# A change to a kernel

A Trainium2 kernel in Tile. Each change is traced through the code before it is run; then its result is given, and at the end why.

## The inputs

From the reference program:

~~~python
D_MODEL = 1024
BATCH = 1
SEQ = 2048
DEPTH = 1
HEAD_DIM = 128
MIX_WIDTH = D_MODEL
GDN_WIDTH = MIX_WIDTH // 2
RET_WIDTH = MIX_WIDTH - GDN_WIDTH
GDN_HEADS = GDN_WIDTH // HEAD_DIM
RET_HEADS = RET_WIDTH // HEAD_DIM
SHORT_CONV = 4
FFN_CONV = 3
D_FF = ((8 * D_MODEL // 3 + 255) // 256) * 256
CHUNK = 64
RET_ROPE_BASE = 10000.0
EPS = 1e-6
IN_SPLITS = (GDN_WIDTH, GDN_WIDTH, GDN_WIDTH, GDN_WIDTH, GDN_HEADS, GDN_HEADS,
             RET_WIDTH, RET_WIDTH, RET_WIDTH, RET_WIDTH)
IN_COLS = 4 * GDN_WIDTH + 2 * GDN_HEADS + 4 * RET_WIDTH
kernel_name = "hybrid_gdn_retention_convffn"
_drawn_inputs = setup_inputs
def setup_inputs(seed: int = 0) -> dict:
    key = jax.random.key(seed)
    ks = jax.random.split(key, 14)
    f32 = jnp.float32
    x = jax.random.normal(ks[0], (BATCH, SEQ, D_MODEL), f32)
    attn_norm_w = 1.0 + 0.02 * jax.random.normal(ks[1], (DEPTH, D_MODEL), f32)
    w_in = jax.random.normal(ks[2], (DEPTH, D_MODEL, IN_COLS), f32) * D_MODEL ** -0.5
    gdn_conv_w = jax.random.normal(ks[3], (DEPTH, SHORT_CONV, 3 * GDN_WIDTH), f32) * SHORT_CONV ** -0.5
    gdn_a_log = jnp.log(jax.random.uniform(ks[4], (DEPTH, GDN_HEADS), f32, minval=1.0, maxval=16.0))
    dt = jnp.exp(jax.random.uniform(ks[5], (DEPTH, GDN_HEADS), f32,
                                    minval=math.log(1e-3), maxval=math.log(1e-1)))
    gdn_dt_bias = dt + jnp.log(-jnp.expm1(-dt))
    gdn_norm_w = 1.0 + 0.02 * jax.random.normal(ks[6], (DEPTH, HEAD_DIM), f32)
    w_out = jax.random.normal(ks[7], (DEPTH, MIX_WIDTH, D_MODEL), f32) * MIX_WIDTH ** -0.5
    mlp_norm_w = 1.0 + 0.02 * jax.random.normal(ks[8], (DEPTH, D_MODEL), f32)
    w_up = jax.random.normal(ks[9], (DEPTH, D_MODEL, 2 * D_FF), f32) * D_MODEL ** -0.5
    mlp_conv_w = jax.random.normal(ks[10], (DEPTH, FFN_CONV, 2 * D_FF), f32) * FFN_CONV ** -0.5
    w_down = jax.random.normal(ks[11], (DEPTH, D_FF, D_MODEL), f32) * D_FF ** -0.5
    final_norm_w = 1.0 + 0.02 * jax.random.normal(ks[12], (D_MODEL,), f32)
    return {"x": x, "attn_norm_w": attn_norm_w, "w_in": w_in, "gdn_conv_w": gdn_conv_w,
            "gdn_a_log": gdn_a_log, "gdn_dt_bias": gdn_dt_bias, "gdn_norm_w": gdn_norm_w,
            "w_out": w_out, "mlp_norm_w": mlp_norm_w, "w_up": w_up, "mlp_conv_w": mlp_conv_w,
            "w_down": w_down, "final_norm_w": final_norm_w}
def setup_inputs(seed=0):
    import zlib
    import numpy as np
    out = dict(_drawn_inputs(seed))
    spreads = {}
    factors = {'gdn_norm_w': 6.926, 'mlp_norm_w': 4.467, 'final_norm_w': 2.89}
    for name, (base, spread) in spreads.items():
        noise = np.random.default_rng([zlib.crc32(name.encode()), seed]).standard_normal(out[name].shape)
        drawn = base * np.exp(spread * noise) if base else spread * noise
        out[name] = __import__('jax').numpy.asarray(drawn.astype(out[name].dtype))
    for name, factor in factors.items():
        out[name] = (out[name] * factor).astype(out[name].dtype)
    return out
~~~

## The kernel

This version passes the check below.

~~~python
from contextlib import ExitStack
import numpy as np
import concourse.bass as bass
import concourse.tile as tile
from concourse import mybir
from concourse._compat import with_exitstack
F32 = mybir.dt.float32
F32R = mybir.dt.float32r
AF = mybir.ActivationFunctionType
ALU = mybir.AluOpType
PSUM = bass.MemoryType.PSUM
ORDER = [("g1", 0), ("g1", 1), ("g2", 0), ("g1", 2), ("g2", 1), ("g1", 3), ("g2", 2), ("r1", 0), ("g2", 3),
         ("r2", 0), ("r1", 1), ("r2", 1)]
ALT0 = {"kd": "ah", "vp": "ah", "N": "al", "A": "al", "TT": "cc", "o": "cc"}
SUBE = "gpsimd"
NW = 6
LABEL = [None]
NRAW = 3
BUFS = {"ykq": 2, "acc": 2, "kd": 2, "vp": 2, "N": 2, "A": 2, "T": 1, "TT": 2, "Y": 1, "o": 2, "Nb": 1, "D": 1,
        "rot": 2, "mix": 4, "h": 4, "cc": 3, "ah": 4, "al": 4, "X": 2}
P = 128
S = 2048
D = 1024
KT = D // P
TB = 512
NB = S // TB
NT = TB // P
NH = 4
DFF = 2816
NF = DFF // P
EPS = 1e-6
GROUPS = [list(range(g, min(g + 4, NF))) for g in range(0, NF, 4)]
@with_exitstack
def hybrid_block(ctx, tc, x, w_kq, w_v, w_g, w_r, w_o, w_u, w_d, cols, rows, fnr, masks, rot, out):
    nc = tc.nc
    PE, ACT, DVE, POOL = nc.tensor, nc.scalar, nc.vector, nc.gpsimd
    SUB = getattr(nc, SUBE)
    cp = ctx.enter_context(tc.tile_pool(name="cp", bufs=1))
    wp = ctx.enter_context(tc.tile_pool(name="wp", bufs=2))
    ntp = ctx.enter_context(tc.tile_pool(name="ntp", bufs=2))
    ap_ = ctx.enter_context(tc.tile_pool(name="ap", bufs=2))
    sp = ctx.enter_context(tc.tile_pool(name="sp", bufs=2))
    psb = ctx.enter_context(tc.tile_pool(name="psb", bufs=4, space=PSUM))
    drp = ctx.enter_context(tc.tile_pool(name="drp", bufs=2, space=bass.MemoryType.DRAM))
    psm = ctx.enter_context(tc.tile_pool(name="psm", bufs=4, space=PSUM))
    NCOL = cols.shape[1]
    colt = cp.tile([P, NCOL], F32, name="colt")
    nc.sync.dma_start(colt, cols)
    o0 = 0
    n1w = colt[:, 0:8]
    n2w = colt[:, 8:16]
    gcw = colt[:, 16:64].rearrange("p (f t) -> p f t", t=4)
    mcw = colt[:, 64:64 + 132].rearrange("p (f t) -> p f t", t=3)
    gv127 = colt[:, 196:200]
    epsr = colt[:, 200:204]
    rowt = cp.tile([P, rows.shape[1]], F32, name="rowt")
    nc.sync.dma_start(rowt, rows)
    gnw = rowt[:, 0:128]
    alog = rowt[:, 128:132]
    dtb = rowt[:, 132:136]
    mk = cp.tile([P, 5, P], F32, name="mk")
    nc.sync.dma_start(mk, masks)
    ident = mk[:, 0, :]
    U = mk[:, 1, :]
    msk = {s: mk[:, 2 + i, :] for i, s in enumerate((32, 64))}
    eye4 = mk[:, 4, :].rearrange("p (c i) -> p c i", c=4)
    ones = cp.tile([P, P], F32, name="ones")
    POOL.memset(ones, 1.0)
    mhalf = cp.tile([P, 16], F32, name="mhalf")
    POOL.memset(mhalf, -0.5)
    phalf = cp.tile([P, 16], F32, name="phalf")
    POOL.memset(phalf, 0.5)
    eA = cp.tile([P, NH], F32, name="eA")
    ACT.activation(eA, alog, AF.Exp)
    ghalo = cp.tile([P, 12, 3], F32, name="ghalo")
    mhalo = cp.tile([P, 2 * NF, 2], F32, name="mhalo")
    Sst = [cp.tile([P, P], F32, name=f"S{h}") for h in range(NH)]
    Rst = [cp.tile([P, P], F32, name=f"R{h}") for h in range(NH)]
    for t in Sst + Rst:
        POOL.memset(t, 0.0)
    gamma = [1.0 - 2.0 ** (-5 - h) for h in range(NH)]
    WQ = 520
    def load_chunk(src):
        n = src.shape[1]
        step = WQ if n == 4 * WQ else 512
        qs = []
        for o in range(0, n, step):
            hi = wp.tile([P, WQ], F32R, tag="whi", name="whi", bufs=NW)
            lo = wp.tile([P, WQ], F32R, tag="wlo", name="wlo", bufs=NW)
            raw = wp.tile([P, WQ], F32, tag="wraw", name="wraw", bufs=NRAW)
            nc.sync.dma_start(raw[:, :step], src[:, o:o + step])
            ACT.activation(hi[:, :step], raw[:, :step], AF.Copy)
            DVE.tensor_tensor(lo[:, :step], raw[:, :step], hi[:, :step].bitcast(F32), op=ALU.subtract)
            qs.append((hi, lo))
        return qs
    def wcol(w, i, k):
        o = (k % 4) * P
        return tuple(t[:, o:o + P] for t in w[i * 2 + k // 4])
    def wrow(w, k, n):
        o = (k % 2) * n
        return tuple(t[:, o:o + n] for t in w[k // 2])
    def mm3(ps, pairs):
        n = len(pairs)
        for i, (ah, al, bh, bl) in enumerate(pairs):
            PE.matmul(ps, ah, bh, start=(i == 0), stop=False)
            PE.matmul(ps, ah, bl, start=False, stop=False)
            PE.matmul(ps, al, bh, start=False, stop=(i == n - 1))
    def al(tag, shape, dt=F32):
        return ap_.tile(shape, dt, tag=tag, name=tag, bufs=BUFS[tag])
    def bank(nm):
        return psb.tile([P, 512], F32, tag="bk", name=nm)
    def mbank(nm):
        return psm.tile([P, 512], F32, tag="mx", name=nm)
    def small(nm, n=16, bufs=2):
        return sp.tile([P, n], F32, tag=nm, name=nm, bufs=bufs)
    def norm_rstd(src, junk, nm):
        ss = small("ss" + nm, 1)
        ACT.activation(junk, src, AF.Square, accum_out=ss)
        DVE.tensor_scalar(ss, ss, 1.0 / D, EPS, op0=ALU.mult, op1=ALU.add)
        rs = small("rs" + nm, 1)
        POOL.tensor_tensor(rs, ss, mhalf[:, 0:1], op=ALU.pow)
        return rs
    def normT(get_src, wcol, nT, nm):
        xss = []
        for t in range(NT):
            src = get_src(t)
            xs = al("mix", [P, D], F32)
            rs = norm_rstd(src, xs, nm)
            DVE.tensor_scalar(xs, src, rs, None, op0=ALU.mult)
            xss.append(xs)
        for k in range(KT):
            ps = mbank("nps")
            for t in range(NT):
                PE.transpose(ps[:, t * P:(t + 1) * P], xss[t][:, k * P:(k + 1) * P], ident)
            ACT.activation(nT[:, 0, k, :], ps, AF.Copy, scale=wcol[:, k:k + 1])
            DVE.scalar_tensor_tensor(nT[:, 1, k, :], ps, wcol[:, k:k + 1], nT[:, 0, k, :].bitcast(F32),
                                     op0=ALU.mult, op1=ALU.subtract)
    def conv(ps, acc, wt, halo, first, ntap):
        ACT.activation(acc, ps, AF.Copy, scale=wt[:, ntap - 1:ntap])
        for s in range(1, ntap):
            w = wt[:, ntap - 1 - s:ntap - s]
            DVE.scalar_tensor_tensor(acc[:, s:], ps[:, :TB - s], w, acc[:, s:], op0=ALU.mult, op1=ALU.add)
        if not first:
            for s in range(1, ntap):
                w = wt[:, ntap - 1 - s:ntap - s]
                DVE.scalar_tensor_tensor(acc[:, :s], halo[:, ntap - 1 - s:], w, acc[:, :s],
                                         op0=ALU.mult, op1=ALU.add)
        DVE.tensor_copy(halo, ps[:, TB - (ntap - 1):])
    def A_items(b, st):
        items = []
        def gt(h, tag):
            if b == 0 and h is not None:
                if tag == "Nb":
                    return "ykq"
                if tag == "ykq":
                    return "h"
                if h % 2 and tag in ALT0:
                    return ALT0[tag]
            return tag
        def prologue(_):
            st["n1"] = ntp.tile([P, 2, KT, TB], F32R, tag="nT", name="n1T")
            def get(t):
                xt = al("ykq", [P, D], F32)
                nc.sync.dma_start(xt, x[b * TB + t * P: b * TB + (t + 1) * P, :])
                return xt
            normT(get, n1w, st["n1"], "n1")
            st["mix"] = [None] * 4
        items.append((None, prologue, 10))
        def tokmajor(w, ncol, evac):
            n1 = st["n1"]
            for t in range(NT):
                ps = bank("tok")
                mm3(ps[:, :ncol],
                    [(n1[:, 0, k, t * P:(t + 1) * P], n1[:, 1, k, t * P:(t + 1) * P])
                     + wrow(w, k, ncol) for k in range(KT)])
                evac(t, ps)
        def gates(g):
            def f(w):
                if g == 0:
                    st["ab"] = sp.tile([P, 2, NT, NH], F32, tag="ab", name="ab", bufs=1)
                mx = st["mix"][g] = al("mix", [P, NT, 256], F32)
                def evac(t, ps):
                    ACT.activation(mx[:, t, :], ps[:, :256], AF.Silu)
                    DVE.tensor_copy(st["ab"][:, g, t, :], ps[:, 256:260])
                tokmajor(w, 260, evac)
                POOL.tensor_tensor(mx.rearrange("p t (h d) -> p (t h) d", d=P),
                                   mx.rearrange("p t (h d) -> p (t h) d", d=P),
                                   gnw.unsqueeze(1).to_broadcast([P, NT * 2, P]), op=ALU.mult)
            return f
        for g in range(2):
            items.append((w_g[g], gates(g), 11))
        def decays(_):
            ab = st["ab"]
            a = ab[:, 0]
            bb = ab[:, 1].rearrange("p t h -> p (t h)")
            v3 = lambda t: t.rearrange("p (t h) -> p t h", h=NH)
            xa = small("xa", 16, 1)
            DVE.tensor_tensor(v3(xa), a, dtb.unsqueeze(1).to_broadcast([P, NT, NH]), op=ALU.add)
            ax = small("ax", 32, 1)
            ACT.activation(ax[:, :16], xa, AF.Abs)
            ACT.activation(ax[:, 16:], bb, AF.Abs)
            e = small("e", 32, 1)
            ACT.activation(e, ax, AF.Exp, scale=-1.0)
            t1 = small("t1", 32, 1)
            DVE.tensor_scalar(t1, e, 1.0, None, op0=ALU.add)
            ln = small("ln", 16, 1)
            ACT.activation(ln, t1[:, :16], AF.Ln)
            rt = small("rtt", 32, 1)
            DVE.reciprocal(rt, t1)
            cr = small("cr", 16, 1)
            DVE.scalar_tensor_tensor(cr, t1[:, :16], 1.0, e[:, :16], op0=ALU.subtract, op1=ALU.subtract)
            DVE.tensor_tensor(cr, cr, rt[:, :16], op=ALU.mult)
            DVE.tensor_tensor(ln, ln, cr, op=ALU.subtract)
            DVE.scalar_tensor_tensor(ln, xa, 0.0, ln, op0=ALU.max, op1=ALU.add)
            g = st["g"] = small("g")
            DVE.scalar_tensor_tensor(v3(g), v3(ln), -1.0, eA.unsqueeze(1).to_broadcast([P, NT, NH]),
                                     op0=ALU.mult, op1=ALU.mult)
            beta = st["beta"] = small("beta")
            DVE.scalar_tensor_tensor(beta, bb, 0.0, e[:, 16:], op0=ALU.is_ge, op1=ALU.max)
            DVE.tensor_tensor(beta, beta, rt[:, 16:], op=ALU.mult)
            ps = mbank("gps")
            PE.matmul(ps[:, 0:16], U, g, start=True, stop=True)
            PE.matmul(ps[:, 16:32], ones, g, start=True, stop=True)
            gc = small("gc", 32, 1)
            DVE.tensor_copy(gc, ps[:, :32])
            gd = small("gd", 16, 1)
            DVE.tensor_tensor(gd, gc[:, 16:], gc[:, :16], op=ALU.subtract)
            eg = st["eg"] = small("eg", 32)
            ACT.activation(eg, gc, AF.Exp)
            ed = st["ed"] = small("ed")
            ACT.activation(ed, gd, AF.Exp)
            neg = st["neg"] = small("neg")
            DVE.tensor_scalar(neg, eg[:, :16], -1.0, None, op0=ALU.mult)
            ps = mbank("gct")
            PE.transpose(ps[:16, :P], gc[:, :16], ident)
            gt = sp.tile([16, P], F32, tag="rt", name="gt")
            DVE.tensor_copy(gt, ps[:16, :P])
            gd_ = drp.tile([16, P], F32, tag="gdr", name="gdr")
            nc.sync.dma_start(gd_, gt)
            Dm = st["D"] = al("D", [P, 16, P], F32)
            nc.sync.dma_start(Dm.rearrange("p a b -> p (a b)"),
                              gd_.rearrange("a b -> (a b)").partition_broadcast(P))
            for c in range(NT):
                for h in range(NH):
                    j = c * NH + h
                    DVE.tensor_scalar(Dm[:, j, :], Dm[:, j, :], gc[:, j:j + 1], 0.0,
                                      op0=ALU.subtract, op1=ALU.min)
                q4 = Dm[:, c * NH:(c + 1) * NH]
                ACT.activation(q4, q4, AF.Exp)
                POOL.tensor_tensor(q4, q4, U.unsqueeze(1).to_broadcast([P, NH, P]), op=ALU.mult)
        items.append((None, decays, 5))
        def chmajor(w, i):
            n1 = st["n1"]
            ps = bank("chm")
            mm3(ps, [wcol(w, i, k) + (n1[:, 0, k, :], n1[:, 1, k, :]) for k in range(KT)])
            return ps
        def gdn_kq(h):
            def f(w):
                hd = st["hd", h] = {}
                ykq = hd["ykq"] = al(gt(h, "ykq"), [P, 2, TB], F32)
                ss = hd["ss"] = small("sskq", 8)
                pst = []
                for i in range(2):
                    ps = chmajor(w, i)
                    ci = (4 if i == 0 else 0) + h
                    acc = al("acc", [P, TB], F32)
                    conv(ps, acc, gcw[:, ci], ghalo[:, ci], b == 0, 4)
                    ACT.activation(ykq[:, i], acc, AF.Silu)
                    ps = mbank("kqtr")
                    pst.append(ps)
                    for c in range(NT):
                        PE.transpose(ps[:, c * P:(c + 1) * P], ykq[:, i, c * P:(c + 1) * P], ident)
                    for c in range(NT):
                        jk = sp.tile([P, P], F32, tag="rt", name="jk")
                        ACT.activation(jk, ps[:, c * P:(c + 1) * P], AF.Square,
                                       accum_out=ss[:, i * 4 + c:i * 4 + c + 1])
                DVE.tensor_scalar(ss, ss, EPS, None, op0=ALU.add)
                brk = hd["brk"] = small("brk", 4)
                nbrk = hd["nbrk"] = small("nbrk", 4)
                bh = st["beta"].rearrange("p (t h) -> p h t", h=NH)[:, h]
                DVE.reciprocal(brk, ss[:, :4])
                DVE.tensor_tensor(brk, brk, bh, op=ALU.mult)
                DVE.tensor_scalar(nbrk, brk, -1.0, None, op0=ALU.mult)
                sk = hd["sk"] = small("sk", 4)
                POOL.tensor_tensor(sk, ss[:, :4], phalf[:, :4], op=ALU.pow)
                ps = pst[0]
                kd = hd["kd"] = al(gt(h, "kd"), [P, TB], F32)
                for c in range(NT):
                    ACT.activation(kd[:, c * P:(c + 1) * P], ps[:, c * P:(c + 1) * P], AF.Copy,
                                   scale=st["ed"][:, c * NH + h:c * NH + h + 1])
                At = hd["A"] = al(gt(h, "A"), [P, TB], F32)
                Nt = hd["N"] = al(gt(h, "N"), [P, TB], F32)
                for cc in range(2):
                    ps = mbank("kk")
                    for c1 in range(2):
                        c = cc * 2 + c1
                        PE.matmul(ps[:, c1 * 256:(c1 + 1) * 256].rearrange("p (a t) -> p a t", a=2),
                                  ykq[:, 0, c * P:(c + 1) * P], ykq[:, :, c * P:(c + 1) * P],
                                  start=True, stop=True)
                    for c1 in range(2):
                        c = cc * 2 + c1
                        DVE.scalar_tensor_tensor(Nt[:, c * P:(c + 1) * P], ps[:, c1 * 256:c1 * 256 + P],
                                                 nbrk[:, c:c + 1], st["D"][:, c * NH + h, :],
                                                 op0=ALU.mult, op1=ALU.mult)
                        DVE.tensor_tensor(At[:, c * P:(c + 1) * P], ps[:, c1 * 256 + P:c1 * 256 + 256],
                                          st["D"][:, c * NH + h, :], op=ALU.mult)
            return f
        def gdn_v(h):
            def f(w):
                hd = st["hd", h]
                ps = chmajor(w, 0)
                acc = al("acc", [P, TB], F32)
                conv(ps, acc, gcw[:, 8 + h], ghalo[:, 8 + h], b == 0, 4)
                ACT.activation(acc, acc, AF.Silu)
                ps = mbank("vtr")
                for c in range(NT):
                    PE.transpose(ps[:, c * P:(c + 1) * P], acc[:, c * P:(c + 1) * P], ident)
                vp = hd["vp"] = al(gt(h, "vp"), [P, TB], F32)
                for c in range(NT):
                    ACT.activation(vp[:, c * P:(c + 1) * P], ps[:, c * P:(c + 1) * P], AF.Copy,
                                   scale=hd["sk"][:, c:c + 1])
            return f
        v4 = lambda t: t.rearrange("p (c d) -> p c d", d=P)
        bc4 = lambda m: m.unsqueeze(1).to_broadcast([P, NT, P])
        def gdn_base(h):
            def f(_):
                hd = st["hd", h]
                Nt = hd["N"]
                z1 = drp.tile([NT, 4, 32, 32], F32, tag="z1", name="z1")
                for k in range(4):
                    sl = slice(k * 32, (k + 1) * 32)
                    nc.sync.dma_start(z1[:, k].rearrange("c j i -> j c i"), v4(Nt)[sl, :, sl])
                Nb = al(gt(h, "Nb"), [P, 32, 32], F32)
                nc.sync.dma_start(Nb.rearrange("p j i -> p (j i)"),
                                  z1.rearrange("c k j i -> (c k) (j i)").unsqueeze(1).to_broadcast([16, 8, 1024]))
                XX = al("X", [P, 2 * P])
                X = XX[:, :P].rearrange("p (c i) -> p c i", c=4)
                tm = XX[:, P:2 * P].rearrange("p (c i) -> p c i", c=4)
                SUB.tensor_copy(X, eye4)
                for j in range(31):
                    n = 31 - j
                    SUB.tensor_tensor(tm[:, :, :n], Nb[:, j:j + 1, j + 1:].to_broadcast([P, 4, n]),
                                      X[:, :, j:j + 1].to_broadcast([P, 4, n]), op=ALU.mult)
                    SUB.tensor_tensor(X[:, :, j + 1:], X[:, :, j + 1:], tm[:, :, :n], op=ALU.add)
                z2 = drp.tile([NT, 4, 32, 32], F32, tag="z2", name="z2")
                nc.sync.dma_start(z2.rearrange("c k (g a) i -> (c k g) (a i)", g=8), X.rearrange("p c i -> p (c i)"))
                TT = hd["TT"] = al(gt(h, "TT"), [P, TB], F32)
                POOL.memset(TT, 0.0)
                for k in range(4):
                    sl = slice(k * 32, (k + 1) * 32)
                    nc.sync.dma_start(v4(TT)[sl, :, sl], z2[:, k].rearrange("c j i -> j c i"))
                T = hd["T"] = al("T", [P, TB])
                DVE.transpose(T, TT)
            return f
        def gdn_lvl(h, s):
            def f(_):
                hd = st["hd", h]
                Nt, T, TT = hd["N"], hd["T"], hd["TT"]
                ps = mbank("yps")
                for c in range(NT):
                    sl = slice(c * P, (c + 1) * P)
                    PE.matmul(ps[:, sl], Nt[:, sl], T[:, sl], start=True, stop=True)
                Y = al("Y", [P, TB], F32)
                DVE.tensor_tensor(v4(Y), v4(ps), bc4(msk[s]), op=ALU.mult)
                if s < 64:
                    ps1 = mbank("typs")
                    for c in range(NT):
                        sl = slice(c * P, (c + 1) * P)
                        PE.matmul(ps1[:, sl], TT[:, sl], Y[:, sl], start=True, stop=True)
                ps2 = mbank("ttps")
                for c in range(NT):
                    sl = slice(c * P, (c + 1) * P)
                    PE.matmul(ps2[:, sl], Y[:, sl], TT[:, sl], start=True, stop=True)
                if s < 64:
                    DVE.tensor_tensor(T, ps1, T, op=ALU.add)
                DVE.tensor_tensor(TT, ps2, TT, op=ALU.add)
            return f
        def gdn_rec(h, c):
            def f(_):
                hd = st["hd", h]
                j = c * NH + h
                sl = slice(c * P, (c + 1) * P)
                if c == 0:
                    hd["o"] = al(gt(h, "o"), [P, TB], F32)
                    hd["so"] = small("so", 4)
                o, ykq, vp = hd["o"], hd["ykq"], hd["vp"]
                ps = mbank("ks")
                PE.matmul(ps[:, :P], ykq[:, 0, sl], Sst[h], start=True, stop=True)
                PE.matmul(ps[:, P:2 * P], ykq[:, 1, sl], Sst[h], start=True, stop=True)
                DVE.scalar_tensor_tensor(vp[:, sl], ps[:, :P], st["neg"][:, j:j + 1], vp[:, sl],
                                         op0=ALU.mult, op1=ALU.add)
                ACT.activation(o[:, sl], ps[:, P:2 * P], AF.Copy, scale=st["eg"][:, j:j + 1])
                ps = mbank("wps")
                PE.matmul(ps[:, :P], hd["TT"][:, sl], vp[:, sl], start=True, stop=True)
                u = sp.tile([P, P], F32, tag="u", name="u")
                DVE.tensor_scalar(u, ps[:, :P], hd["brk"][:, c:c + 1], None, op0=ALU.mult)
                ps = mbank("sps")
                PE.matmul(ps[:, :P], hd["kd"][:, sl], u, start=True, stop=True)
                DVE.scalar_tensor_tensor(Sst[h], Sst[h], st["eg"][:, 16 + j:17 + j], ps[:, :P],
                                         op0=ALU.mult, op1=ALU.add)
                ps = mbank("ops")
                PE.matmul(ps[:, :P], hd["A"][:, sl], u, start=True, stop=True)
                DVE.tensor_tensor(o[:, sl], ps[:, :P], o[:, sl], op=ALU.add)
                jk = sp.tile([P, P], F32, tag="rt", name="jk")
                ACT.activation(jk, o[:, sl], AF.Square, accum_out=hd["so"][:, c:c + 1])
            return f
        def gdn_fin(h):
            def f(_):
                hd = st["hd", h]
                so = hd["so"]
                qe = small("qe", 4)
                DVE.tensor_scalar(qe, hd["ss"][:, 4:8], P * EPS, None, op0=ALU.mult)
                DVE.scalar_tensor_tensor(so, so, 1.0 / P, qe, op0=ALU.mult, op1=ALU.add)
                fr = small("fr", 4)
                POOL.tensor_tensor(fr, so, mhalf[:, :4], op=ALU.pow)
                mx = st["mix"][h // 2]
                hs = slice((h % 2) * P, (h % 2 + 1) * P)
                for c in range(NT):
                    DVE.scalar_tensor_tensor(mx[:, c, hs], hd["o"][:, c * P:(c + 1) * P], fr[:, c:c + 1],
                                             mx[:, c, hs], op0=ALU.mult, op1=ALU.mult)
            return f
        def ret_rot(p, which):
            tag = "kd" if which == "k" else "N"
            def f(w):
                dst = [al(tag, [P, TB], F32) for _ in range(2)]
                for i in range(2):
                    st["rh", 2 * p + i, which] = dst[i]
                def evac(t, ps):
                    rt = al("rot", [P, 2, P])
                    nc.sync.dma_start(rt, rot[b, t])
                    for i in range(2):
                        src = ps[:, i * P:(i + 1) * P]
                        tt = sp.tile([P, P], F32, tag="rt", name="rtmp")
                        DVE.tensor_tensor(tt, src, rt[:, 0, :], op=ALU.mult)
                        d = dst[i][:, t * P:(t + 1) * P]
                        DVE.tensor_tensor(d.rearrange("p (a s) -> p a s", s=2),
                                          src.rearrange("p (a s) -> p a s", s=2)[:, :, ::-1],
                                          rt[:, 1, :].rearrange("p (a s) -> p a s", s=2), op=ALU.mult)
                        POOL.tensor_tensor(d, d, tt, op=ALU.add)
                tokmajor(w, 256, evac)
            return f
        def ret_v(p):
            def f(w):
                dst = [al("vp", [P, TB], F32) for _ in range(2)]
                for i in range(2):
                    st["rh", 2 * p + i, "v"] = dst[i]
                def evac(t, ps):
                    for i in range(2):
                        ACT.activation(dst[i][:, t * P:(t + 1) * P], ps[:, i * P:(i + 1) * P], AF.Copy,
                                       scale=gv127[:, 2 * p + i:2 * p + i + 1])
                tokmajor(w, 256, evac)
            return f
        def ret_g(p):
            def f(w):
                mx = st["mix"][2 + p] = al("mix", [P, NT, 256], F32)
                def evac(t, ps):
                    ACT.activation(mx[:, t, :], ps[:, :256], AF.Silu)
                tokmajor(w, 256, evac)
            return f
        def ret_head(h):
            def f(_):
                k, q, v = (st["rh", h, n] for n in "kqv")
                kq = al("ykq", [P, 2, TB], F32)
                for i, s in enumerate((k, q)):
                    ps = mbank("rtr")
                    for c in range(NT):
                        PE.transpose(ps[:, c * P:(c + 1) * P], s[:, c * P:(c + 1) * P], ident)
                    ACT.activation(kq[:, i], ps, AF.Copy)
                At = al("A", [P, TB], F32)
                ps = mbank("rkk")
                for c in range(NT):
                    sl = slice(c * P, (c + 1) * P)
                    PE.matmul(ps[:, sl], kq[:, 0, sl], kq[:, 1, sl], start=True, stop=True)
                DVE.scalar_tensor_tensor(v4(At), v4(ps), float(gamma[h] ** -128), bc4(U), op0=ALU.mult, op1=ALU.mult)
                ps = mbank("ro")
                o = al("o", [P, TB], F32)
                so = small("rso", 4)
                for c in range(NT):
                    sl = slice(c * P, (c + 1) * P)
                    PE.matmul(ps[:, sl], At[:, sl], v[:, sl], start=True, stop=False)
                    PE.matmul(ps[:, sl], kq[:, 1, sl], Rst[h], start=False, stop=True)
                    ps1 = mbank("rr")
                    PE.matmul(ps1[:, :P], k[:, sl], v[:, sl], start=True, stop=True)
                    DVE.scalar_tensor_tensor(Rst[h], Rst[h], float(gamma[h] ** 128), ps1[:, :P],
                                             op0=ALU.mult, op1=ALU.add)
                ACT.activation(o, ps, AF.Copy)
                for c in range(NT):
                    jk = sp.tile([P, P], F32, tag="rt", name="jk")
                    ACT.activation(jk, o[:, c * P:(c + 1) * P], AF.Square, accum_out=so[:, c:c + 1])
                fr = small("rfr", 4)
                DVE.tensor_scalar(so, so, 1.0 / P, epsr[:, h:h + 1], op0=ALU.mult, op1=ALU.add)
                POOL.tensor_tensor(fr, so, mhalf[:, :4], op=ALU.pow)
                mx = st["mix"][2 + h // 2]
                hs = slice((h % 2) * P, (h % 2 + 1) * P)
                for c in range(NT):
                    DVE.scalar_tensor_tensor(mx[:, c, hs], o[:, c * P:(c + 1) * P], fr[:, c:c + 1],
                                             mx[:, c, hs], op0=ALU.mult, op1=ALU.mult)
            return f
        def g1(h):
            return [(w_kq[h], gdn_kq(h), 17), (w_v[h], gdn_v(h), 6), (None, gdn_base(h), 0)]
        def g2(h):
            return ([(None, gdn_lvl(h, s), 2) for s in (32, 64)] + [(None, gdn_rec(h, c), 1) for c in range(NT)]
                    + [(None, gdn_fin(h), 0)])
        def r1(p):
            return [(w_r[4 * p + i], fn, 11)
                    for i, fn in enumerate((ret_rot(p, "k"), ret_rot(p, "q"), ret_v(p), ret_g(p)))]
        def r2(p):
            return [(None, ret_head(2 * p + i), 4) for i in range(2)]
        for op, i in ORDER:
            items += {"g1": g1, "g2": g2, "r1": r1, "r2": r2}[op](i)
        return items
    def B_items(b, st):
        items = []
        def mixt(_):
            mT = st["mT"] = ntp.tile([P, 2, KT, TB], F32R, tag="nT", name="mixT")
            for k in range(KT):
                mx = st["mix"][k // 2]
                hs = slice((k % 2) * P, (k % 2 + 1) * P)
                ps = mbank("mxt")
                for c in range(NT):
                    PE.transpose(ps[:, c * P:(c + 1) * P], mx[:, c, hs], ident)
                ACT.activation(mT[:, 0, k, :], ps, AF.Copy)
                DVE.tensor_tensor(mT[:, 1, k, :], ps, mT[:, 0, k, :].bitcast(F32), op=ALU.subtract)
            st["h"] = []
            for t in range(NT):
                ht = al("h", [P, D])
                nc.sync.dma_start(ht, x[b * TB + t * P: b * TB + (t + 1) * P, :])
                st["h"].append(ht)
        items.append((None, mixt, 4))
        def wout(dc):
            def f(w):
                mT = st["mT"]
                for t in range(NT):
                    ps = bank("wo")
                    mm3(ps[:, :256],
                        [(mT[:, 0, k, t * P:(t + 1) * P], mT[:, 1, k, t * P:(t + 1) * P])
                         + wrow(w, k, 256) for k in range(KT)])
                    hs = st["h"][t][:, dc * 256:(dc + 1) * 256]
                    DVE.tensor_tensor(hs, ps[:, :256], hs, op=ALU.add)
            return f
        for dc in range(4):
            items.append((w_o[dc], wout(dc), 11))
        def n2(_):
            st["n2"] = ntp.tile([P, 2, KT, TB], F32R, tag="nT", name="n2T")
            normT(lambda t: st["h"][t], n2w, st["n2"], "n2")
        items.append((None, n2, 10))
        return items
    def C_items(b, st):
        items = []
        def up(f):
            def fn(w):
                n2 = st["n2"]
                accs = []
                for i in range(2):
                    ps = bank("up")
                    mm3(ps, [wcol(w, i, k) + (n2[:, 0, k, :], n2[:, 1, k, :]) for k in range(KT)])
                    acc = al("cc", [P, TB])
                    ci = i * NF + f
                    conv(ps, acc, mcw[:, ci], mhalo[:, ci], b == 0, 3)
                    accs.append(acc)
                ACT.activation(accs[0], accs[0], AF.Silu)
                DVE.tensor_tensor(accs[1], accs[0], accs[1], op=ALU.mult)
                ah = al("ah", [P, TB], F32R)
                alo = al("al", [P, TB], F32R)
                ACT.activation(ah, accs[1], AF.Copy)
                DVE.tensor_tensor(alo, accs[1], ah.bitcast(F32), op=ALU.subtract)
                st["act", f] = (ah, alo)
            return fn
        def down(g, dh):
            fl = GROUPS[g]
            def fn(w):
                for t in range(NT):
                    ps = bank("dn")
                    mm3(ps, [(st["act", f][0][:, t * P:(t + 1) * P], st["act", f][1][:, t * P:(t + 1) * P],
                               w[i][0][:, :512], w[i][1][:, :512])
                             for i, f in enumerate(fl)])
                    hs = st["h"][t][:, dh * 512:(dh + 1) * 512]
                    DVE.tensor_tensor(hs, ps, hs, op=ALU.add)
            return fn
        for g, fl in enumerate(GROUPS):
            for f in fl:
                items.append((w_u[f], up(f), 10.4))
            for dh in range(2):
                n = len(fl) * 512
                off = dh * 1024 if len(fl) == 2 else 0
                idx = 2 * g + (dh if len(fl) == 4 else 0)
                items.append((w_d[idx][:, off:off + n], down(g, dh), 10.4 * len(fl) / 4))
        def fin(_):
            fnw = al("mix", [P, D], F32)
            nc.sync.dma_start(fnw, fnr)
            for t in range(NT):
                ht = st["h"][t]
                jk = al("ykq", [P, D], F32)
                rs = norm_rstd(ht, jk, "nf")
                DVE.scalar_tensor_tensor(ht, ht, rs, fnw, op0=ALU.mult, op1=ALU.mult)
                nc.sync.dma_start(out[b * TB + t * P: b * TB + (t + 1) * P, :], ht)
        items.append((None, fin, 0))
        return items
    def merge(la, lb):
        ta = sum(i[2] for i in la) or 1
        tb = sum(i[2] for i in lb) or 1
        tagged = []
        c = 0
        for i in la:
            tagged.append((c / ta, 0, i))
            c += i[2]
        c = 0
        for i in lb:
            tagged.append((c / tb, 1, i))
            c += i[2]
        tagged.sort(key=lambda t: (t[0], t[1]))
        return [t[2] for t in tagged]
    sts = [dict() for _ in range(NB)]
    seq = A_items(0, sts[0])
    for b in range(NB):
        seq += B_items(b, sts[b])
        ci = C_items(b, sts[b])
        seq += merge(A_items(b + 1, sts[b + 1]), ci) if b + 1 < NB else ci
    LA = 1
    order = [i for i, it in enumerate(seq) if it[0] is not None]
    loaded = {}
    nxt = 0
    done = 0
    for i, it in enumerate(seq):
        LABEL[0] = i, it[1].__qualname__.split(".")[-3] if it[1].__qualname__.count("<locals>") > 2 else it[1].__name__
        while nxt < len(order) and nxt <= done + LA:
            loaded[order[nxt]] = load_chunk(seq[order[nxt]][0])
            nxt += 1
        if it[0] is not None:
            it[1](loaded.pop(i))
            done += 1
        else:
            it[1](None)
def _consts():
    i = np.arange(P)
    m = np.zeros((P, 5, P), np.float32)
    m[:, 0] = np.eye(P)
    m[:, 1] = (i[:, None] <= i[None, :])
    def lvl(s):
        a, c = i[:, None], i[None, :]
        return ((a // (2 * s) == c // (2 * s)) & (a // s % 2 == 1) & (c // s % 2 == 0)).astype(np.float32)
    m[:, 2], m[:, 3] = lvl(32), lvl(64)
    m[:, 4] = np.eye(32, dtype=np.float32).reshape(8, P)[i % 8]
    lin = np.arange(64, dtype=np.float32) / np.float32(63)
    ang = np.repeat((np.float32(1.0) / np.power(np.float32(10000.0), lin)).astype(np.float32), 2)
    ph = np.arange(S, dtype=np.float32)[:, None] * ang[None, :]
    cos = np.cos(ph.astype(np.float64)).astype(np.float32)
    sin = np.sin(ph.astype(np.float64)).astype(np.float32)
    sin[:, 0::2] *= -1
    rot = np.stack([cos, sin]).reshape(2, NB, NT, P, P).transpose(1, 2, 3, 0, 4)
    g = 1.0 - 2.0 ** (-5.0 - np.arange(4))
    gv = g[None, :] ** (127.0 - i[:, None]) * P ** -0.5
    er = EPS * g[None, :] ** (-2.0 * (i[:, None] + 1.0))
    return m, np.ascontiguousarray(rot), gv.astype(np.float32), er.astype(np.float32)
def _pack2(a, b):
    return np.concatenate([_pack(a, KT), _pack(b, KT)], 1)
def _pack(w, kt):
    c = w.shape[1]
    return np.ascontiguousarray(w.reshape(kt, P, c).transpose(1, 0, 2).reshape(P, kt * c))
def kernel(**inputs):
    import concourse.bacc as _bacc
    from concourse.bass_utils import run_bass_kernel_spmd as _run
    inp = {k: np.asarray(v) for k, v in inputs.items()}
    w_in = inp["w_in"][0]
    w_kq, w_v, w_r = [], [], []
    for h in range(NH):
        a = h * P
        w_kq.append(_pack2(w_in[:, 512 + a:640 + a], w_in[:, a:a + P]))
        w_v.append(_pack(w_in[:, 1024 + a:1152 + a], KT))
    w_g = [_pack(np.concatenate([w_in[:, 1536 + 256 * g:1792 + 256 * g], w_in[:, 2048 + 4 * g:2052 + 4 * g]], 1), KT)
           for g in range(2)]
    for p in range(2):
        for base in (2568, 2056, 3080, 3592):
            w_r.append(_pack(w_in[:, base + 256 * p:base + 256 * (p + 1)], KT))
    w_o = [_pack(inp["w_out"][0][:, 256 * d:256 * (d + 1)], KT) for d in range(4)]
    wu = inp["w_up"][0]
    w_u = [_pack2(wu[:, f * P:(f + 1) * P], wu[:, DFF + f * P:DFF + (f + 1) * P])
           for f in range(NF)]
    wd = inp["w_down"][0]
    w_d = []
    for fl in GROUPS:
        blk = wd[fl[0] * P:(fl[-1] + 1) * P]
        cs = [_pack(blk[:, 512 * d:512 * (d + 1)], len(fl)) for d in range(2)]
        w_d += cs if len(fl) == 4 else [np.concatenate(cs, 1)]
    masks, rot, gv, er = _consts()
    cols = np.concatenate([
        inp["attn_norm_w"][0].reshape(KT, P).T,
        inp["mlp_norm_w"][0].reshape(KT, P).T,
        inp["gdn_conv_w"][0].reshape(4, 12, P).transpose(2, 1, 0).reshape(P, 48),
        inp["mlp_conv_w"][0].reshape(3, 2 * NF, P).transpose(2, 1, 0).reshape(P, 6 * NF),
        gv, er], 1)
    row = np.concatenate([inp["gdn_norm_w"][0], inp["gdn_a_log"][0], inp["gdn_dt_bias"][0]])
    rows = np.broadcast_to(row[None], (P, row.shape[0]))
    arrs = {
        "x": inp["x"][0], "w_kq": np.stack(w_kq), "w_v": np.stack(w_v), "w_g": np.stack(w_g),
        "w_r": np.stack(w_r), "w_o": np.stack(w_o), "w_u": np.stack(w_u), "w_d": np.stack(w_d),
        "cols": cols, "rows": rows, "fnr": np.broadcast_to(inp["final_norm_w"][None], (P, D)), "masks": masks, "rot": rot,
    }
    nc = _bacc.Bacc("TRN2", target_bir_lowering=False, num_devices=1, dynamic_dma_scratch_size=1024)
    arrays, args = {}, []
    for name, a in arrs.items():
        a = np.ascontiguousarray(a)
        arrays[f"in_{name}"] = a
        args.append(nc.dram_tensor(f"in_{name}", a.shape, mybir.dt.from_np(a.dtype), kind="ExternalInput").ap())
    args.append(nc.dram_tensor("out_0_dram", (S, D), F32, kind="ExternalOutput").ap())
    with tile.TileContext(nc) as tc:
        hybrid_block(tc, *args)
    r = _run(nc, [arrays], core_ids=[0])
    return r.results[0]["out_0_dram"].reshape(1, S, D)
~~~

## The check

Each version is built for the chip and then run in the instruction-level simulator with its race detector on. The run must end, and the outputs must be finite and agree with the reference within bounds. A version can fail by a data race, a semaphore race, a deadlock, NaN or inf, wrong values, a read of memory that it has not written, or a refusal by the build. The simulator fills memory that was never written with NaN and refuses most reads of bytes that still belong to an earlier tile. Tile gives a tile its slot at its first write; tiles of one tag take their slots in the order in which the code first writes them, while other ready work may be reordered; a deadlock over slots is found when the kernel is built.

## Change 1, to the kernel above

~~~diff
--- before.py
+++ after.py
@@ -9,9 +9,11 @@
 AF = mybir.ActivationFunctionType
 ALU = mybir.AluOpType
 PSUM = bass.MemoryType.PSUM
-ORDER = [("g1", 0), ("g1", 1), ("g2", 0), ("g1", 2), ("g2", 1), ("g1", 3), ("g2", 2), ("r1", 0), ("g2", 3),
+ORDER0 = [("g1", 0), ("g1", 1), ("r1", 0), ("g2", 0), ("g1", 2), ("r2", 0), ("g2", 1), ("g1", 3), ("g2", 2), ("r1", 1), ("g2", 3),
+          ("r2", 1)]
+ORDER = [("g1", 0), ("g1", 1), ("g2", 0), ("g1", 2), ("g2", 1), ("g1", 3), ("g2", 2), ("g2", 3), ("r1", 0),
          ("r2", 0), ("r1", 1), ("r2", 1)]
-ALT0 = {"kd": "ah", "vp": "ah", "N": "al", "A": "al", "TT": "cc", "o": "cc"}
+ALT0 = {"kd": "ah", "vp": "cc", "N": "al"}
 SUBE = "gpsimd"
 NW = 6
 LABEL = [None]
@@ -149,13 +151,13 @@
     def A_items(b, st):
         items = []
         def gt(h, tag):
-            if b == 0 and h is not None:
+            if b == 0:
+                if h is None:
+                    return ALT0.get(tag, tag)
                 if tag == "Nb":
                     return "ykq"
                 if tag == "ykq":
                     return "h"
-                if h % 2 and tag in ALT0:
-                    return ALT0[tag]
             return tag
         def prologue(_):
             st["n1"] = ntp.tile([P, 2, KT, TB], F32R, tag="nT", name="n1T")
@@ -422,7 +424,7 @@
         def ret_rot(p, which):
             tag = "kd" if which == "k" else "N"
             def f(w):
-                dst = [al(tag, [P, TB], F32) for _ in range(2)]
+                dst = [al(gt(None, tag), [P, TB], F32) for _ in range(2)]
                 for i in range(2):
                     st["rh", 2 * p + i, which] = dst[i]
                 def evac(t, ps):
@@ -441,7 +443,7 @@
             return f
         def ret_v(p):
             def f(w):
-                dst = [al("vp", [P, TB], F32) for _ in range(2)]
+                dst = [al(gt(None, "vp"), [P, TB], F32) for _ in range(2)]
                 for i in range(2):
                     st["rh", 2 * p + i, "v"] = dst[i]
                 def evac(t, ps):
@@ -506,7 +508,7 @@
                     for i, fn in enumerate((ret_rot(p, "k"), ret_rot(p, "q"), ret_v(p), ret_g(p)))]
         def r2(p):
             return [(None, ret_head(2 * p + i), 4) for i in range(2)]
-        for op, i in ORDER:
+        for op, i in (ORDER if b else ORDER0):
             items += {"g1": g1, "g2": g2, "r1": r1, "r2": r2}[op](i)
         return items
     def B_items(b, st):
@@ -703,7 +705,7 @@
         arrays[f"in_{name}"] = a
         args.append(nc.dram_tensor(f"in_{name}", a.shape, mybir.dt.from_np(a.dtype), kind="ExternalInput").ap())
     args.append(nc.dram_tensor("out_0_dram", (S, D), F32, kind="ExternalOutput").ap())
-    with tile.TileContext(nc) as tc:
+    with tile.TileContext(nc, schedule_with_timeline_sim=True) as tc:
         hybrid_block(tc, *args)
     r = _run(nc, [arrays], core_ids=[0])
     return r.results[0]["out_0_dram"].reshape(1, S, D)
~~~

### Trace

1. The hunks in diff order.
 - Constants: a new list `ORDER0`; in `ORDER`, `("g2", 3)` moves before `("r1", 0)`; `ALT0` shrinks to `kd→ah`, `vp→cc`, `N→al`, so `A`, `TT` and `o` leave it.
 - `gt`: at b == 0 the odd-head rerouting goes; a call with `h is None` now consults `ALT0`.
 - `ret_rot` and `ret_v`: destinations at b == 0 come from `ah`, `al` and `cc`.
 - Item loop: `ORDER0` for b == 0, `ORDER` otherwise.
 - `TileContext(nc, schedule_with_timeline_sim=True)`.

2. Shapes under the new tags. `ah` and `al` hold [P, 512] F32R tiles and `cc` holds [P, 512] F32. The retention tiles are [P, 512] F32, so each slot stays 2 KiB per partition and no pool grows. The tiles are new objects with dtype F32, written whole by `evac` over t = 0..3 before `ret_head` reads them. Nothing stale is read by that route.

3. Are there enough slots in `ah`, `al` and `cc` at b == 0? `r1(0)` takes 2 of 4 `ah`, 2 of 4 `al` and 2 of 3 `cc`. `r1(1)` takes the next two of each. For `cc`, the first is the free third slot and the second needs a tile of `r1(0)`, last read in `r2(0)`. `ORDER0` has `r2(0)` at position 6 and `r1(1)` at position 10, so `r2(0)` precedes the new request. `C_items(0)` takes these tags only after `B_items(0)`. The count is enough.

4. GDN tiles at b == 0 now use their own tags for every head: `kd`, `vp`, `N`, `TT`, `A`, `o` with 2 slots each, and `T` with 1. For `kd`, heads 0 and 1 fill the two slots; head 2 comes after `g2(0)` and head 3 after `g2(1)`. `vp`, `N` and `TT` follow the same pattern, and `ret_rot`/`ret_v` do not touch these tags at b == 0.
 `T`: `g1(1)` writes head 1's T through `gdn_base(1)` while T of head 0 is read in `gdn_lvl(0)`. That request precedes `g2(0)` in the code, as it did in the old `ORDER`. It only delays T of head 1, whose first reader is in `g2(1)`; `g2(0)` needs only the earlier T. The `r1(0)` work placed between uses no `T`. This closes.

5. Tag `ykq` (2 slots): at b == 0, `Nb` uses it and so does `ret_head`'s `kq`. Each `Nb` is consumed inside its own `gdn_base`, so those slots come free without any later item. `o`: head 0's o is allocated at `gdn_rec(0, 0)` and last read in `gdn_fin(0)`, both inside `g2(0)`, so both slots can be free for the o tiles of `r2(0)`.

6. Tag `A` (`"A": 2`). The writers in code order at b == 0 are `gdn_kq(h)` through `At = hd["A"] = al(gt(h, "A"), [P, TB], F32)`, now always tag `A`, and `ret_head` through `At = al("A", [P, TB], F32)`. Running `ORDER0`:
 - `g1(0)`: A of head 0 takes slot 0.
 - `g1(1)`: A of head 1 takes slot 1.
 - `r1(0)`: none.
 - `g2(0)`: the last read of A of head 0 is `PE.matmul(ps[:, :P], hd["A"][:, sl], u, ...)` at c = 3; slot 0 is released.
 - `g1(2)`: A of head 2 takes slot 0.
 - `r2(0)`: `ret_head(0)` asks for a third tile. Live now are head 1 (last read in `g2(1)`, position 7) and head 2 (last read in `g2(2)`, position 9).
 So the retention At can start only after `g2(1)` has read A of head 1.

7. Could the scheduler run `g2(1)` ahead of the stalled `ret_head(0)`? Other ready work may be reordered, so this depends on what `g2(1)` shares with `ret_head(0)`. Both draw from tag `mx` in `psm`, with 4 slots, and tiles of one tag are first written in code order.
 The `mx` order of `ret_head(0)` is `rtr`, `rtr`, `rkk`, `ro`, then four `rr`. The first write of `ro` is `PE.matmul(ps[:, sl], At[:, sl], v[:, sl], start=True, stop=False)` at c = 0. It reads At, and At is written by `DVE.scalar_tensor_tensor(v4(At), ...)`, which waits for an `A` slot.
 The first `mx` tiles of `g2(1)` are `yps`, `typs`, `ttps`, then `ks`, `wps`, `sps`, `ops`, all after `ro` in the code. The read of A of head 1 is the matmul into `ops`, which therefore comes after `ro`.

8. The cycle written out: `ro` first write → needs retention At → needs the slot of A of head 1 → needs the `ops` matmuls of `gdn_rec(1, 0..3)` → need `mx` tiles → come after `ro`'s first write. Does another release break it? The other occupant of `A` is head 2, whose reads are in `g2(2)`, behind even more `mx` tiles. Could At take slot 0 before head 2 does? Code order inside tag `A` puts head 2 first, since `g1(2)` precedes `r2(0)`. No edge of the cycle depends on timing.

9. Did the earlier order avoid this? Old b == 0: odd heads used `al` for A, and `r2(0)` came after `g2(3)`, when no GDN A was live. For b > 0, the new `ORDER` puts `g2(3)` before `r1(0)`: `A` holds heads 0 and 1, then 2 after `g2(0)`, then 3 after `g2(1)`, and retention comes only after all four are consumed. `kd`, `N` and `vp` also have both slots free by `r1(0)`. Only the first block is affected.

10. Remaining hunks. Data dependence of `r1`/`r2` on `st`: `st["mix"][2 + p]` is set in `ret_g(p)` before `ret_head`; `Rst` is touched only by retention. `mix` has four tiles, two from the gates and two from `ret_g`, and the four from the prologue are finished by then. The new `TileContext` argument changes how the schedule is chosen; its implementation is not printed, but first-write order within a tag is a stated rule.

11. Weighing. No wrong value, stale read or new operand illegality was found in the rerouted tiles. The fault is three live `A` tiles in two slots in `ORDER0` at `r2(0)`, closed into a cycle by the ordered `mx` banks. It holds on every schedule that keeps first-write order, and it is met when the kernel is built, before any simulation. The forecast is a deadlock over slots.

Verdict before the run: it deadlocks (chance of passing: 5 in 100).

### Result

The version deadlocked.

~~~text
DeadlockException: Deadlock detected!
Tile rot_2851 (needed by I-2852, InstDMACopy from kernel.py::432) is waiting for a slot of tag 'rot' (without tag= or offset=, a tile's tag is its name) of pool 'ap' (bufs=2); all of that tag's slots are held by rot_2781, rot_2816.
Tile TT_2635 (needed by I-2636, InstMemset from kernel.py::350) is waiting for a slot of tag 'TT' (without tag= or offset=, a tile's tag is its name) of pool 'ap' (bufs=2); all of that tag's slots are held by TT_1140, TT_2114.
Tile A_2135 (needed by I-2141, InstTensorScalarPtr from kernel.py::476) is waiting for a slot of tag 'A' (without tag= or offset=, a tile's tag is its name) of pool 'ap' (bufs=2); all of that tag's slots are held by A_1947, A_961.
Tile h_3637 (needed by I-3638, InstDMACopy from kernel.py::529) is waiting for a slot of tag 'h' (without tag= or offset=, a tile's tag is its name) of pool 'ap' (bufs=4); all of that tag's slots are held by h_1842, h_2351, h_3635, h_856.
Tile tok_2922 (needed by I-2923, InstMatmult from kernel.py::107) is waiting for a slot of tag 'bk' of pool 'psb' (bufs=4); all of that tag's slots are held by tok_2756, tok_2791, tok_2826, tok_2861.
Tile whi_2908 (needed by I-2912, InstActivation from kernel.py::94) is waiting for a slot of tag 'whi' (without tag= or offset=, a tile's tag is its name) of pool 'wp' (bufs=6); all of that tag's slots are held by whi_2538, whi_2544, whi_2550, whi_2556, whi_2896, whi_2902.
Tile wraw_3070 (needed by I-3071, InstDMACopy from kernel.py::93) is waiting for a slot of tag 'wraw' (without tag= or offset=, a tile's tag is its name) of pool 'wp' (bufs=3); all of that tag's slots are held by wraw_2910, wraw_2916, wraw_3064.
Tile X_6134 (needed by I-6135, InstTensorCopy from kernel.py::341) is waiting for a slot of tag 'X' (without tag= or offset=, a tile's tag is its name) of pool 'ap' (bufs=2); all of that tag's slots are held by X_2569, X_5585.
[cut]
~~~

## Trying a fix

Steps 6 to 8 found this: A_2135, needed by the InstTensorScalarPtr I-2141, is the retention At of `ret_head(0)`. Its holders A_1947 and A_961 are likely heads 2 and 1. Put `("g2", 1)` before `("r2", 0)`; no extra slot is then needed. The message is cut.

~~~diff
--- before.py
+++ after.py
@@ -10,5 +10,5 @@
 ALU = mybir.AluOpType
 PSUM = bass.MemoryType.PSUM
-ORDER0 = [("g1", 0), ("g1", 1), ("r1", 0), ("g2", 0), ("g1", 2), ("r2", 0), ("g2", 1), ("g1", 3), ("g2", 2), ("r1", 1), ("g2", 3),
+ORDER0 = [("g1", 0), ("g1", 1), ("r1", 0), ("g2", 0), ("g1", 2), ("g2", 1), ("r2", 0), ("g1", 3), ("g2", 2), ("r1", 1), ("g2", 3),
           ("r2", 1)]
 ORDER = [("g1", 0), ("g1", 1), ("g2", 0), ("g1", 2), ("g2", 1), ("g1", 3), ("g2", 2), ("g2", 3), ("r1", 0),
~~~

After `g2(1)`, only head 2 holds an `A` slot, so both retention heads can use the other in turn before head 3 asks. `r2(0)` still precedes `r1(1)`, so the three `cc` slots suffice. `T` of head 2 needs only `g2(1)`. Slot sizes and space totals do not change. The remaining risk is a fault hidden by the deadlock, chiefly under `schedule_with_timeline_sim=True`; no counted tag shows one, so a pass is likely. Chance of passing: 86 in 100.

The patched version passed the check.

The run confirms that the new order builds and passes the simulated check; the patched version was not run on a chip. It cures the fault by changing only `ORDER0`, and every tag keeps its slot count. It gives up placing `ret_head(0)` and `ret_head(1)` before the items of `g2(1)`. Routing retention's `At` to `al` in the first block, where that tag has two spare slots at `r2(0)`, is another place to mend.

## Why change 1 failed

The deciding rules are the count of two `A` slots, from `BUFS`, and first writes of one tag in code order, from the check's description. Before the change, head 1's `A` came from `al` in the first block, and `r2(0)` followed `g2(3)`, when no GDN `A` was live. The build's message does not print the `mx` edge; that edge is derived from the code.

On a chip. The build stops while the instructions are being ordered, so no program exists and nothing reaches a chip.

The trace in hindsight. The forecast was right, by the right cause. Steps 6 to 8 decided it and hold. The printed part of the message confirms the shortage of `A` slots but names no heads and shows no `mx` edge. Step 7's list of the `mx` tiles of `g2(1)` leaves out the second `yps` and `ttps`, of `gdn_lvl(1, 64)`, which come before `ks`; they too are after `ro`, so the cycle stands. False is step 10's "`Rst` is touched only by retention": `for t in Sst + Rst` also writes it by `POOL.memset` at the start, which does no harm. Step 10 left the implementation of `schedule_with_timeline_sim` open; the patched version keeps that argument and passes, so it alone is not fatal.

To carry over. When work items are reordered between other items' producer and consumer, count the live tiles of each tag at every request, and check whether the item that frees a slot needs a tile of any shared tag, in SBUF or PSUM, whose first write comes after one that the waiting item holds up.
